# A change to a kernel

A Trainium2 kernel in raw Bass for eight cores. Each change is traced through the code before it is run; then its result is given, and at the end why.

## The inputs

From the reference program:

~~~python
D_MODEL = 1024
BATCH = 16
SEQ = 2048
DEPTH = 2
EPS = 1e-6
POOL_WINDOWS = (2, 4, 8, 16)
POOL_GROUPS = 4
POOL_DH = D_MODEL // 8
POOL_WIDTH = POOL_GROUPS * POOL_DH
CONV_WIDTH = D_MODEL // 2
CONV_K = 3
AB_IN = POOL_WIDTH + 3 * CONV_WIDTH
AB_OUT = POOL_WIDTH + CONV_WIDTH
SGU_CHUNK = 128
SGU_GROUPS = 4
SGU_DH = D_MODEL // 8
SGU_WIDTH = SGU_GROUPS * SGU_DH
SB_HEADS = 8
SB_DH = 64
SB_WIDTH = SB_HEADS * SB_DH
SB_BLOCK = 128
CD_IN = 2 * SGU_WIDTH + 3 * SB_WIDTH
CD_OUT = SGU_WIDTH + SB_WIDTH
D_FF = 4 * D_MODEL
N_AB = (DEPTH + 1) // 2
N_CD = DEPTH // 2
kernel_name = 'hybrid_pool_conv_sgu_stickbreak_trunk'
def setup_inputs(seed: int = 0) -> dict:
    key = jax.random.key(seed)
    ks = jax.random.split(key, 20)
    nrm = jax.random.normal
    f32 = jnp.float32
    res_scale = 1.0 / math.sqrt(2 * DEPTH)
    return {
        'x': nrm(ks[0], (BATCH, SEQ, D_MODEL), f32),
        'mix_norm_g': 1.0 + 0.01 * nrm(ks[1], (DEPTH, D_MODEL), f32),
        'mlp_norm_g': 1.0 + 0.01 * nrm(ks[2], (DEPTH, D_MODEL), f32),
        'ab_w_in': nrm(ks[3], (N_AB, D_MODEL, AB_IN), f32) * D_MODEL ** -0.5,
        'pool_w': nrm(ks[4], (N_AB, POOL_GROUPS, POOL_DH, POOL_DH), f32) * POOL_DH ** -0.5,
        'pool_scale': 1.0 + 0.02 * nrm(ks[5], (N_AB, POOL_GROUPS, POOL_DH), f32),
        'conv_w': nrm(ks[6], (N_AB, CONV_K, CONV_WIDTH), f32) * CONV_K ** -0.5,
        'conv_b': 0.01 * nrm(ks[7], (N_AB, CONV_WIDTH), f32),
        'ab_w_out': nrm(ks[8], (N_AB, AB_OUT, D_MODEL), f32) * AB_OUT ** -0.5 * res_scale,
        'cd_w_in': nrm(ks[9], (N_CD, D_MODEL, CD_IN), f32) * D_MODEL ** -0.5,
        'sgu_norm_g': 1.0 + 0.01 * nrm(ks[10], (N_CD, SGU_WIDTH), f32),
        'sgu_norm_b': 0.01 * nrm(ks[11], (N_CD, SGU_WIDTH), f32),
        'sgu_w': nrm(ks[12], (N_CD, SGU_GROUPS, SGU_CHUNK, SGU_CHUNK), f32) * SGU_CHUNK ** -0.5,
        'sgu_b': 1.0 + 0.01 * nrm(ks[13], (N_CD, SGU_GROUPS, SGU_CHUNK), f32),
        'cd_w_out': nrm(ks[14], (N_CD, CD_OUT, D_MODEL), f32) * CD_OUT ** -0.5 * res_scale,
        'mlp_w1': nrm(ks[15], (DEPTH, D_MODEL, D_FF), f32) * D_MODEL ** -0.5,
        'mlp_w2': nrm(ks[16], (DEPTH, D_FF, D_MODEL), f32) * D_FF ** -0.5 * res_scale,
        'final_norm_g': 1.0 + 0.01 * nrm(ks[17], (D_MODEL,), f32),
    }
~~~

## The kernel

This version passes the check below. Parts that the changes do not touch are left out, as marked.

~~~python
import contextlib
import collections
import numpy as np
import concourse.bass as bass
import concourse.mybir as mybir
from concourse.bass_utils import run_bass_kernel_spmd
F32 = mybir.dt.float32
BF16 = mybir.dt.bfloat16
AF = mybir.ActivationFunctionType
ALU = mybir.AluOpType
NCORES = 8
SEQ = 2048
# ... lines 13 to 19 left out
NV = 5
# ... lines 21 to 28 left out
STAGES = (("F", 0, 0), ("M", 0, 0), ("F", 0, 1), ("M", 0, 1), ("S", 0, 0), ("F", 1, 0), ("M", 1, 0),
          ("F", 1, 1), ("M", 1, 1), ("S", 0, 1), ("S", 1, 0), ("S", 1, 1))
LAST = len(STAGES) - 1
# ... lines 32 to 109 left out
        self.kind, self.s, self.u = STAGES[n]
        self.t, self.i, self.q, self.tick, self.nt, self.hf = t, i, q, tick, nt, hf
        self.bs = self.tn = -1
        self.wts = ()
def w2_order(n):
    first = [(c, t, None) for c in range(4) for t in range(2)] + [(c, 0, None) for c in range(4, 8)]
    if n != LAST:
        return first + [(c, 1, None) for c in range(4, 8)]
    return first + [(c, 1, hf) for hf in range(2) for c in range(4, 8)]
def groups():
    out = []
    tick = 0
# ... lines 122 to 125 left out
    for n, (kind, s, u) in enumerate(STAGES):
# ... lines 127 to 153 left out
        for q in range(2):
# ... lines 155 to 161 left out
            for c, t, hf in ([(c, t, None) for c in range(8) for t in range(2)] if q == 0 else w2_order(n)):
                put(n, k, k - k0, "w2", t, c, q, 2 if hf is None else 1, hf)
# ... lines 164 to 167 left out
    if g.ph in ("xb", "gc", "pa", "gb"):
        return [B_L0IN + g.i * 4 + ("xb", "gc", "pa", "gb").index(g.ph)]
    if g.ph == "out":
        return [(B_L0OUT if l == 0 else B_L1OUT) + g.i]
    if g.ph == "w1":
        return [B_MLP[l] + g.q * 32 + g.i]
    if g.ph == "w2":
        return [B_MLP[l] + g.q * 32 + 16 + g.i * 2 + f for f in range(2)]
    if g.ph == "u":
        return [B_U + g.i]
    if g.ph in ("vv", "v"):
        return [(B_VV if g.ph == "vv" else B_V) + f for f in range(4)]
    return [(B_K if g.ph == "k" else B_Q) + g.i]
def kept_use(b):
    if b >= B_L1OUT:
        return b % 2
    if b >= B_V:
        return 2
    if b >= B_U:
        return 0
    if b >= B_MLP[0]:
        return int(b % 4 == 0 or b >= B_U - 8)
    return int(b >= B_L0OUT or b < 8)
class Visit:
    def __init__(self, v, s, u, tq, a, c, r):
        self.v, self.s, self.u, self.tq, self.a, self.c, self.r = v, s, u, tq, a, c, r
        self.nch = u * 2 + tq + 1
        self.first, self.end = c == self.nch - 1, c == 0
        self.w = [(r + e + 1) * 128 if self.first else 512 for e in range(2)]
        self.tick = None
class Plan:
    def __init__(self):
        self.groups = groups()
        self.by = {}
        self.start = {}
        for g in self.groups:
            self.by[(g.n, g.k)] = g
# ... lines 205 to 210 stand in the diff
        self.banks()
        self.spread()
    def tick_m(self, n, m):
        return self.by[(n, m + (32 if STAGES[n][0] == "F" else 0))].tick
    def gid_m(self, n, m):
        return self.by[(n, m + (32 if STAGES[n][0] == "F" else 0))].gid
    def weights(self):
        pos = 0
        live = {}
        uses = collections.Counter()
        self.loads = []
        self.seen = {}
        for g in self.groups:
            ws = []
            for b in blocks_of(g):
                key = (g.n, b)
                if key not in live:
                    live[key] = pos
                    use = uses[b]
                    uses[b] += 1
                    if use == kept_use(b):
                        self.seen[b] = pos
                    self.loads.append(dict(pos=pos, b=b, slot=pos % RING, first=g.gid, last=g.gid, fresh=use <= kept_use(b),
                                           keep=use == kept_use(b)))
                    pos += 1
                ws.append(live[key])
                self.loads[live[key]]["last"] = g.gid
            g.wts = tuple(ws)
        self.load_at = collections.defaultdict(list)
        for x in self.loads:
            if x["pos"] >= RING:
                old = self.loads[x["pos"] - RING]
                self.load_at[min(old["last"] + (RELOAD if old["keep"] and x["fresh"] else 0), x["first"] - 4)].append(x)
        self.keep_at = collections.defaultdict(list)
        for x in self.loads:
            if x["keep"]:
                self.keep_at[max(x["first"] - KEEP, 0)].append(x)
    def attention(self):
        S = self.start
        spans = {(0, 0): (S[1] + 20, S[3] + 10), (0, 1): (S[3] + 20, S[6] + 5), (1, 0): (S[6] + 20, S[8] + 10), (1, 1): (S[8] + 20, S[11] - 12)}
        rate = np.ones(self.end + 64)
        for g in self.groups:
            if g.ph in ("u", "vv", "v", "k", "q"):
                rate[g.tick] = RATE_M
            elif g.ph in ("xb", "gc", "pa", "gb"):
                rate[g.tick] = RATE_IN
            elif g.m is not None and (g.m < 16 or g.m >= 104):
                rate[g.tick:g.tick + g.nt] = RATE_OUT
            if (g.n in (4, 9) and g.m >= JOIN0) or (g.n == 5 and g.k < JOIN1) or (g.n == 10 and g.m < JOIN1):
                rate[g.tick:g.tick + g.nt] = 0.0
            elif g.n == 5 and g.m is None:
                rate[g.tick] = RATE_IN2
        self.visits = []
        self.qk_at = {}
        self.av_at = {}
        for (s, u), (a0, a1) in spans.items():
            vs = []
            for tq in range(2):
                for a in range(4):
                    for c in range(u * 2 + tq, -1, -1):
                        for r in (0, 2):
                            x = Visit(len(self.visits), s, u, tq, a, c, r)
                            self.visits.append(x)
                            vs.append(x)
            cost = np.array([sum(x.w) / 512.0 + 0.3 for x in vs])
            room = np.cumsum(rate[a0 + 2:a1 - 14])
            at = np.concatenate([[0.0], np.cumsum(cost)[:-1]]) / cost.sum() * room[-1]
# ... lines 278 to 289 stand in the diff
        for x in self.visits:
            for e in range(2):
                it = (x, e)
                self.sig_at[x.tick - 1 + SIG * e].append(it)
                for h in range(2):
                    self.scan_at[x.tick + SCAN + 2 * e + h].append((x, e, h))
                self.cy_at[x.tick + CARRY + 2 * e].append(it)
                self.sub_at[x.tick + SUB + 2 * e].append(it)
                self.tr_at[x.tick + TURN + 2 * e].append(it)
    def carry(self, x, e):
        return (x.v * 2 + e) % NCARRY
    def before(self, x):
        return self.visits[x.v - 2]
    def aux(self):
        self.aux_at = collections.defaultdict(list)
        self.pb_at = collections.defaultdict(list)
        self.norm_at = {}
        for n, (kind, s, u) in enumerate(STAGES):
            T = self.start[n]
            if kind == "F":
                for p in range(8):
                    g = self.by[(n, 4 * p + 2)]
                    off = (3, 4, 5, 5)[3 - g.i]
                    self.pb_at[T + 4 * p + off].append(g)
                    self.aux_at[T + 4 * p + off + 4].append(("map", n, p))
            if kind == "M":
                for i in range(8):
                    self.aux_at[T + (10, 12, 14, 16, 19, 21, 23, 25)[i]].append(("sgu", n, i))
                continue
            self.norm_at[("r2", n, 0)] = self.tick_m(n, R2A)
            self.norm_at[("r2", n, 1)] = self.tick_m(n, R2B)
            if n != LAST:
                self.norm_at[("nrm", n, 0)] = self.tick_m(n, 109) + 1
                self.norm_at[("nrm", n, 1)] = self.start[n + 1] + (JOIN if (kind, STAGES[n + 1][0]) == ("S", "F") else 3)
            else:
                self.norm_at[("nrm", n, 0)] = self.tick_m(n, 111)
                self.norm_at[("half", n, 0)] = self.tick_m(n, 114)
                self.norm_at[("half", n, 1)] = self.end
                self.half_at = {self.end: (0, 0, 8), self.end + 1: (1, 0, 8)}
        self.aux_at[self.tick_m(0, 8)].append(("bias",))
        self.norm_at[("x", 0, 1)] = 6
        self.pre = {}
        for n in (0, 2, 5):
            for t in range(2):
                b = self.mm0[n] + 16 + 60 * t
                self.pre[(n, t)] = b
                self.norm_at[("pre", n, t)] = b + 39
# ... lines 337 to 342 stand in the diff
        for g in self.groups:
            for tick in range(g.tick, g.tick + g.nt):
                for a in self.aux_at.get(tick, ()):
                    self.aux_bs[a] = bs
                    bs += 1
                if tick == g.tick:
                    g.bs = bs
                    bs += 1
            if g.ph in ("w1", "w2"):
                g.tn = tn
                tn += 1
        for a in self.aux_at.get(self.end, ()):
            self.aux_bs[a] = bs
            bs += 1
    def spread(self):
        tab = lambda: collections.defaultdict(list)
        self.sq_at, self.sum_at, self.tree_at, self.mul_at = tab(), tab(), tab(), tab()
        self.xl_at, self.hl_at, self.spill_at, self.out_at, self.ml_at, self.dsp_at = tab(), tab(), tab(), tab(), tab(), tab()
        for n, (kind, s, u) in enumerate(STAGES):
            if kind == "M":
                continue
            for t in range(2):
                for c in range(8):
                    a = self.tick_m(n, 4 + c + 8 * t)
                    self.sq_at[a].append(("r2", n, c, t))
                    if c % 2:
                        self.sum_at[a + 1].append(("r2", n, c // 2, t))
                    if c % 4 == 3:
                        self.tree_at[a + 1].append(("r2", n, c // 4, t))
            for i, (c, t, hf) in enumerate(w2_order(n)):
                if hf is not None:
                    continue
                g = self.by[(n, i + 96 + (32 if kind == "F" else 0))]
                e = g.tick + g.nt - 1
                self.sq_at[e + 1].append(("nrm", n, c, t))
                if c % 2:
                    self.sum_at[e + 1].append(("nrm", n, c // 2, t))
                if kind == "F":
                    self.spill_at[e + 2].append((n, c, t))
            for t in range(2):
# ... lines 383 to 390 stand in the diff
        for c in range(8):
            self.sq_at[XSQ + c // 2].append(("x", 0, c, 1))
        for (n, t), b in self.pre.items():
            for c in range(8):
                self.xl_at[b + 3 * c].append((n, t, 0, c))
                self.sq_at[b + 3 * c + 4].append(("pre", n, c, t))
                if c % 2:
                    self.sum_at[b + 3 * c + 5].append(("pre", n, c // 2, t))
                if c % 4 == 3:
                    self.tree_at[b + 3 * c + 6].append(("pre", n, c // 4, t))
                self.xl_at[b + 36 + 3 * c].append((n, t, 1, c))
                self.mul_at[b + 43 + 3 * c].append(("pre", n, c, t))
        for n in (0, 2, 5, 7):
            for t in range(2):
                for c in range(8):
                    a = self.start[n + 2] - 4 + 2 * (t * 8 + c) if STAGES[n + 2][0] == "F" else self.start[n + 1] + HLOAD + t * 8 + c
                    self.hl_at[a].append((n + 2, c, t))
        for t in range(2):
            for c in range(8):
                self.hl_at[self.start[5] + 6 + 12 * t + c].append((5, c, t))
        for n in (10, 11):
            for t in range(2):
                a = self.norm_at[("nrm", n - 1, t)]
                for c in range(3):
                    self.hl_at[self.tick_m(n - 1, 100) if t == 0 else self.start[n] + 1 + c].append((n, c, t))
# ... lines 416 to 422 stand in the diff
                    self.ml_at[self.start[n - 1] + 25 + 9 * t].append((n, t, None))
                    for a in range(4):
                        self.ml_at[self.start[n - 1] + 30 + 4 * t + a].append((n, t, a))
                else:
# ... lines 427 to 439 stand in the diff
    return "act" if relu_engine(g) == "act" and (g.i % 2 == 0 or not 16 <= g.m < 32) else "pool"
def add_engine(g):
    return "dve" if g.hf is not None or g.q == 1 and g.i == 7 else "pool"
RATE_IN = 0.3
RATE_OUT = 0.6
RATE_M = 0.6
RATE_IN2 = 0.3
JOIN0 = 108
# ... lines 448 to 453 stand in the diff
R2B = 27
KEEP = 2
RELOAD = 0
HLOAD = 8
SCAN = -1
CARRY = 1
SUB = 1
TURN = 3
WARM = 48
FILL0 = 10
FILLX = 2
FILLW = 3
XSQ = 1
MULS = (3, 3)
NEXT_F = {0: 2, 2: 5, 5: 7}
class Quiet:
    def then_inc(self, sem, step):
        return self
    def put(self, *a, **k):
        return self
    matmul = activation = tensor_tensor = tensor_scalar = scalar_tensor_tensor = tensor_tensor_scan = put
    tensor_copy = memset = bn_stats = bn_aggr = dma_start = dma_start_transpose = put
class Lane:
    def __init__(self, marks, eng):
        self.marks, self.eng, self.passed = marks, eng, {}
        self.do = Quiet() if eng is None else eng
    def wait_ge(self, name, value):
        if self.eng is not None and self.passed.get(name, 0) < value:
            self.passed[name] = value
            self.eng.wait_ge(self.marks.sems[name], value)
class Marks:
    def __init__(self):
        self.at, self.count, self.sems = {}, {}, {}
    def inc(self, name, *keys, step=1):
        self.count[name] = self.count.get(name, 0) + step
        for key in keys:
            self.at[key] = (name, self.count[name])
        return self.sems.get(name), step
    def land(self, name, *keys):
        return self.inc(name, *keys, step=16)
    def due(self, *key):
        return self.at.get(key, ("", 0)) if not self.sems else self.at[key]
    def restart(self, sems):
        self.count, self.sems = {}, sems
class Trunk:
    def __init__(self):
        nc = self.nc = bass.Bass("TRN2", target_bir_lowering=False, dynamic_dma_scratch_size=4096)
        self.P = Plan()
        self.marks = Marks()
# ... lines 503 to 515 left out
    def sb(self, name, shape, dt, off=None):
# ... lines 517 to 520 left out
        if off is None:
# ... lines 522 to 527 left out
    def alloc(self):
# ... lines 529 to 551 left out
        self.st6 = sb("st6", [128, NV, 8], F32)
# ... lines 553 to 555 left out
        self.Pr = sb("P", [128, NP, 2, PW], F32)
# ... lines 557 to 577 left out
        self.vt, self.vn = [], []
        for i in range(NV):
            t, o = sb("vt%d" % i, [128, 512], F32, o)
            self.vt.append(t)
            t, o = sb("vn%d" % i, [128, 512], BF16, o)
            self.vn.append(t)
        self.ps = [nc.alloc_psum_tensor("ps%d" % i, [128, 1024], F32) for i in range(4)]
# ... lines 585 to 598 left out
        P = self.P
# ... lines 600 to 603 left out
        P = self.P
# ... lines 605 to 636 left out
    def tensor_program(self, pe):
        P, due, inc = self.P, self.marks.due, self.marks.inc
# ... lines 639 to 647 left out
        for g in P.groups:
            for tick in range(g.tick, g.tick + g.nt):
                for a in P.aux_at.get(tick, ()):
                    self.pe_small(pe, a)
                if tick in P.av_at:
                    self.pe_value(pe, P.av_at[tick])
# ... lines 654 to 656 left out
        for a in P.aux_at.get(P.end, ()):
# ... lines 658 to 661 left out
    def pe_main(self, pe, g, half):
        P, due, inc = self.P, self.marks.due, self.marks.inc
# ... lines 664 to 693 left out
        if g.ph == "w2" and g.hf is not None:
# ... lines 695 to 698 left out
        for f in halves:
# ... lines 700 to 703 left out
            for k in range(8):
                if fine is not None:
# ... lines 706 to 718 left out
    def pe_small(self, pe, a):
        P, due, inc = self.P, self.marks.due, self.marks.inc
# ... lines 721 to 729 left out
        elif a[0] == "sgu":
            pe.wait_ge(*due("vn", a[1], a[2]))
            pe.wait_ge(*due("wmt"))
            for g in range(4):
                gs = slice(g * 128, (g + 1) * 128)
                ins = pe.do.matmul(out[:, gs], lhsT=self.vn[a[2] % NV][:, gs], rhs=self.wmt[:, gs], start=True, stop=True, skip_group_check=True)
# ... lines 736 to 754 left out
    def pe_logits(self, pe, x):
        due, inc = self.marks.due, self.marks.inc
        pe.wait_ge(*due("qT", x.s, x.u, x.a, x.tq))
# ... lines 758 to 760 left out
        for e in range(2):
            il = x.tq * 4 + x.r + e
# ... lines 763 to 767 left out
    def pe_value(self, pe, x):
        due, inc = self.marks.due, self.marks.inc
# ... lines 770 to 777 left out
        av = self.ps[i // 2][:, (i % 2) * 512:(i % 2) * 512 + 512]
        for j in range(4):
            q0 = j * 128 if x.first else 0
            for h in range(2):
                ins = pe.do.matmul(av[h * 64:(h + 1) * 64, q0:512],
# ... lines 783 to 785 left out
    def ao_before(self, x):
        return self.P.ao[(x.s, x.u, x.a, x.tq)] - 1
    def scalar_program(self, act):
        P, due, inc = self.P, self.marks.due, self.marks.inc
        act.wait_ge(*due("cf"))
        act.do.activation(out=self.rtmp[:, 0, 0:1], in_=self.cf[:, 72:73], func=AF.Ln).then_inc(*inc("act_warm", ("act_warm",)))
# ... lines 792 to 799 left out
        for tick in range(P.end, P.end + 10):
            self.act_beside(act, tick)
    def act_main(self, act, g):
        P, due, inc = self.P, self.marks.due, self.marks.inc
# ... lines 804 to 824 left out
        elif g.ph == "out":
            if prev == "M":
                act.wait_ge(*due(*self.last_mm(g.n - 1)))
            elif prev == "S":
# ... lines 829 to 847 left out
        elif g.ph == "w2" and g.hf is not None:
# ... lines 849 to 862 left out
        elif g.ph == "vv":
            if g.i >= NV:
                act.wait_ge(*due("gated", g.n, g.i - NV))
            act.wait_ge(*due(*self.last_mm(g.n - 1)))
            act.wait_ge(*due("mm", g.gid))
            act.do.activation(out=self.vt[g.i % NV][:], in_=ps, func=AF.Gelu).then_inc(
                *inc("act_free", ("free", g.bs), ("vt", g.n, g.i)))
        elif g.ph == "v":
            if g.n == 1:
                act.wait_ge(*due("sbias"))
            elif g.s == 1:
                act.wait_ge(*due("value", max(x.v for x in P.visits if x.s == 0) // 2))
# ... lines 875 to 877 left out
        elif g.ph == "k":
            if g.s == 1:
                act.wait_ge(*due("logits", max(x.v for x in P.visits if x.s == 0)))
# ... lines 881 to 883 left out
        elif g.ph == "q":
            if g.n > 1:
                act.wait_ge(*due("logits", max(x.v for x in P.visits if (x.s, x.u) < (g.s, g.u))))
# ... lines 887 to 890 left out
        due = self.marks.due
# ... lines 892 to 899 left out
    def act_square(self, act, key):
        due, inc = self.marks.due, self.marks.inc
        kind, n, c, t = key
        i, odd = c // 2, c % 2
        P = self.P
        Xf = self.sq_rows(kind)[1]
        for k in SQ_AFTER.get(c, ()):
# ... lines 907 to 927 left out
        act.do.activation(out=Xf[:, SQ[i][odd], t * 256:(t + 1) * 256], in_=src.rearrange("p (a n) -> p a n", a=2),
                       func=AF.Square).then_inc(*inc("act_square", ("sq", kind, n, c, t)))
    def act_norm(self, act, key):
        due, inc = self.marks.due, self.marks.inc
        kind, n, t = key
        P = self.P
        cols = slice(0, 256) if kind == "half" else slice(0, TT)
        ps = self.bank(P.aux_bs[key])[:, cols]
# ... lines 936 to 939 left out
        elif kind in ("nrm", "pre", "half") and key in self.norm_prev:
            act.wait_ge(*due(*self.norm_prev[key]))
        act.wait_ge(*due("small", key))
        act.do.activation(out=m, in_=ps, func=AF.Ln, scale=1.0 / D, bias=self.gcol(60)).then_inc(
            *inc("act_free", ("free", P.aux_bs[key]), ("ln", key)))
        act.wait_ge(*due("ln", key))
        act.do.activation(out=m, in_=m, func=AF.Exp, scale=-1.0 if kind == "r2" else -0.5).then_inc(*inc("act_ms", ("ms", key)))
    def act_beside(self, act, tick):
        P, due, inc = self.P, self.marks.due, self.marks.inc
        for x, e in P.sig_at.get(tick, ()):
# ... lines 950 to 952 left out
        for a in P.aux_at.get(tick, ()):
# ... lines 954 to 960 left out
        for x, e in P.cy_at.get(tick, ()):
# ... lines 962 to 968 left out
        x = P.av_at.get(tick)
        if x is not None and x.end:
            k = P.ao[(x.s, x.u, x.a, x.tq)]
# ... lines 972 to 976 left out
        for key in P.sq_at.get(tick, ()):
            self.act_square(act, key)
        for a in P.aux_at.get(tick + 1, ()):
# ... lines 980 to 982 left out
        due = self.marks.due
# ... lines 984 to 990 left out
        P, due, inc = self.P, self.marks.due, self.marks.inc
# ... lines 992 to 1003 left out
        for tick in range(P.end, P.end + 10):
            self.dve_beside(dve, tick)
    def first_norm(self, dve, c, t):
        due, inc = self.marks.due, self.marks.inc
        dve.wait_ge(*due("ms", ("x", 0, t)))
        dve.wait_ge(*due("small", ("x", 0, t)))
        dve.do.scalar_tensor_tensor(out=self.X1[:, c, self.ts(t)], in0=self.h[:, c, self.ts(t)], scalar=self.gcol(c),
                                 in1=self.ms_of("x", t), op0=ALU.mult, op1=ALU.mult).then_inc(*inc("dve_x", ("x", 0, c, t)))
    def square_sum(self, eng, name, key):
        due, inc = self.marks.due, self.marks.inc
        kind, n, i, t = key
        X, Xf = self.sq_rows(kind)
        hs = slice(t * 256, (t + 1) * 256)
        eng.wait_ge(*due("sq", kind, n, 2 * i, t))
        eng.wait_ge(*due("sq", kind, n, 2 * i + 1, t))
        eng.do.tensor_tensor(out=X[:, SQ[i][2], self.ts(t)].rearrange("p (a n) -> p a n", a=2), in0=Xf[:, SQ[i][0], hs],
                          in1=Xf[:, SQ[i][1], hs], op=ALU.add).then_inc(*inc(name, ("sum", kind, n, i, t)))
    def dve_main(self, dve, g):
        P, due, inc = self.P, self.marks.due, self.marks.inc
        ts = self.ts(g.t)
        ps = self.bank(g.bs)
        p = g.q % 2
        if g.ph == "gc":
            if g.q >= 2:
                dve.wait_ge(*due("conv_set", g.n, g.q - 2))
                dve.wait_ge(*due("halo_out", g.n, g.q - 2))
            dve.wait_ge(*due("halo_in", g.n, g.q))
            dve.wait_ge(*due("y0", g.n, g.q))
            dve.wait_ge(*due("mm", g.gid))
            dve.do.tensor_tensor(out=self.CC[p][:, 2:514], in0=ps, in1=self.CY[p][:], op=ALU.mult).then_inc(
                *inc("dve_free", ("free", g.bs), ("cc", g.n, g.q)))
        elif g.ph == "pa":
            for k in (1, 0):
                dve.wait_ge(*due("y1" if k else "y2", g.n, g.q))
                dve.do.scalar_tensor_tensor(out=self.CY[p][:], in0=self.CC[p][:, k:k + 512], scalar=self.gcol(44 + k * 4 + g.i),
                                         in1=self.CY[p][:], op0=ALU.mult, op1=ALU.add).then_inc(
                    *inc("dve_conv", ("y2" if k else "y3", g.n, g.q)))
        elif g.ph == "gb":
            self.mix_room(dve, g)
            dve.wait_ge(*due("y3", g.n, g.q))
            dve.wait_ge(*due("mm", g.gid))
            dve.do.tensor_tensor(out=self.mix[:, 4 + g.i, ts], in0=ps, in1=self.CY[p][:], op=ALU.mult).then_inc(
# ... lines 1046 to 1051 stand in the diff
                              op=ALU.add).then_inc(*inc("dve_free", ("free", g.bs)))
        elif g.ph == "w1" and relu_engine(g) == "dve":
            if g.tn >= NTMP:
                dve.wait_ge(*due("tmp", g.tn - NTMP))
            dve.wait_ge(*due("mm", g.gid))
            dve.do.tensor_scalar(out=self.tmp[:, g.tn % NTMP, :], in0=ps, scalar1=0.0, scalar2=None, op0=ALU.max).then_inc(
                *inc("dve_free", ("free", g.bs)))
        elif g.ph == "w2":
            cols = slice(0, TT) if g.hf is None else slice(g.hf * 256, g.hf * 256 + 256)
            m = self.tmp[:, g.tn % NTMP, 0:cols.stop - cols.start]
            dve.wait_ge(*due("tmp", g.tn - NTMP))
            dve.wait_ge(*due("ms", ("r2", g.n, g.t)))
            dve.wait_ge(*due("mm", g.gid))
            dve.do.tensor_tensor(out=m, in0=ps[:, 0:cols.stop - cols.start], in1=self.ms[:, g.t, cols], op=ALU.mult).then_inc(
                *inc("dve_free", ("free", g.bs)))
            if add_engine(g) == "dve":
                self.add_back(dve, "dve_h", g)
            if g.hf is not None and g.i % 2:
                i = g.i // 2
                rows = [range(8)[sl][g.hf] for sl in SQ[i][0:2]]
                hs = slice(256, 512)
                dve.wait_ge(*due("hsq", g.i - 1, g.hf))
                dve.wait_ge(*due("hsq", g.i, g.hf))
                if g.hf:
                    dve.wait_ge(*due("sum", "half", g.n, i, 0))
                dve.do.tensor_tensor(out=self.X2[:, SQ[i][2], TT + g.hf * 256:TT + g.hf * 256 + 256], in0=self.X2f[:, rows[0], hs],
                                  in1=self.X2f[:, rows[1], hs], op=ALU.add).then_inc(*inc("dve_sum", ("sum", "half", g.n, i, g.hf)))
    def add_back(self, eng, name, g):
        due, inc = self.marks.due, self.marks.inc
        cols = self.ts(g.t) if g.hf is None else slice(TT + g.hf * 256, TT + g.hf * 256 + 256)
        m = self.tmp[:, g.tn % NTMP, 0:cols.stop - cols.start]
        h = self.h[:, g.i, cols]
        if g.q == 1:
            eng.wait_ge(*due("h1", g.n, g.i, g.t))
        else:
            eng.wait_ge(*due("x2", g.n, g.i, g.t))
            eng.wait_ge(*due("sq", "r2", g.n, g.i, g.t))
        eng.wait_ge(*due("free", g.bs))
        eng.do.tensor_tensor(out=h, in0=m, in1=h, op=ALU.add).then_inc(
            *inc(name, ("tmp", g.tn), (("h1", "h2")[g.q], g.n, g.i, g.t if g.hf is None else 2 + g.hf)))
    def dve_beside(self, dve, tick):
        P, due, inc = self.P, self.marks.due, self.marks.inc
        for key in P.mul_at.get(tick, ()):
            if key[0] == "pre":
                kind, n, c, t = key
# ... lines 1097 to 1099 left out
                dve.do.scalar_tensor_tensor(out=self.X1[:, c, self.ts(t)], in0=self.stg[:, (t * 16 + 8 + c) % 3, :], scalar=self.gcol(c),
                                         in1=self.ms_of("pre", t), op0=ALU.mult, op1=ALU.mult).then_inc(
                    *inc("dve_x", ("x1", NEXT_F[n], c, t)))
                continue
            n, c, t = key
# ... lines 1105 to 1108 left out
            if STAGES[n][0] == "F":
                dve.do.scalar_tensor_tensor(out=self.X2[:, c, self.ts(t)], in0=self.h[:, c, self.ts(t)], scalar=self.gcol(16 + c),
                                         in1=m, op0=ALU.mult, op1=ALU.mult).then_inc(*inc("dve_x", ("xm", n + 1, c, t)))
            else:
# ... lines 1113 to 1120 left out
                dve.do.scalar_tensor_tensor(out=self.out_buf(n, c, t), op0=ALU.mult, op1=ALU.mult, **a).then_inc(
                    *inc("dve_out", ("result", n, c, t)))
        if XSQ <= tick < XSQ + 4:
            self.square_sum(dve, "dve_sum", ("x", 0, tick - XSQ, 1))
        if tick in (6, 7):
            for c in range(8)[4 * tick - 24:4 * tick - 20]:
                self.first_norm(dve, c, 1)
        if tick in P.half_at:
            hf, c0, c1 = P.half_at[tick]
            for c in range(c0, c1):
                dve.wait_ge(*due("ms", ("half", LAST, hf)))
                dve.wait_ge(*due("mm", P.groups[-1].gid - 4 + 4 * hf))
                dve.do.scalar_tensor_tensor(out=self.half_buf(c, hf), scalar=self.gcol(32 + c), op0=ALU.mult,
                                         in0=self.h[:, c, TT + hf * 256:TT + hf * 256 + 256].rearrange("p (a n) -> p a n", a=2),
                                         in1=self.ms_of("half", hf)[:, 0:256].rearrange("p (a n) -> p a n", a=2),
                                         op1=ALU.mult).then_inc(*inc("dve_out", ("result_half", c, hf)))
        self.dve_gating(dve, tick)
        for g in P.pb_at.get(tick, ()):
# ... lines 1139 to 1141 left out
            dve.do.scalar_tensor_tensor(out=self.PB[p][:], in0=self.PS[p][:, 16:528], scalar=1.0 / w, in1=self.PA[p][:, 16:528],
                                     op0=ALU.mult, op1=ALU.subtract).then_inc(
                *inc("dve_diff", ("diff0", g.n, g.q), *([] if g.u == 0 and g.t == 0 else [("diff", g.n, g.q)])))
        for x, e, h in P.scan_at.get(tick, ()):
            self.dve_scan(dve, x, e, h)
    def dve_scan(self, dve, x, e, h):
        P, due, inc = self.P, self.marks.due, self.marks.inc
        w = x.w[e]
        it = x.v * 2 + e
        pr = self.Pr[:, it % NP]
        if h == 0:
            if it >= NP:
                dve.wait_ge(*due("sub", it - NP))
                y = P.visits[(it - NP) // 2]
                if not y.end:
                    dve.wait_ge(*due("carry", y.v, (it - NP) % 2))
            if x.first:
                dve.do.memset(pr[:, :, w:w + 1], 1.0).then_inc(*inc("dve_edge", ("edge", it)))
            else:
                b = P.before(x)
                dve.wait_ge(*due("carry", b.v, e))
                dve.do.tensor_copy(out=pr[:, :, w:w + 1],
                                in_=self.cry[:, P.carry(b, e), :].rearrange("p (h o) -> p h o", o=1)).then_inc(
                    *inc("dve_edge", ("edge", it)))
        low = self.cb[:, 768 - w:768] if x.first else self.cb[:, 128:128 + w]
        init = 1.0 if x.first else self.cry[:, P.carry(P.before(x), e), h:h + 1]
        dve.wait_ge(*due("sigmoid", x.v, e))
        dve.wait_ge(*due("cb"))
        dve.do.tensor_tensor_scan(out=pr[:, h, 0:w][:, ::-1], data0=self.ps[e][:, h * 512:h * 512 + w][:, ::-1],
                               data1=low[:, ::-1], initial=init, op0=ALU.mult, op1=ALU.max).then_inc(
            *inc("dve_scan", ("scan", x.v, e, h)))
    def dve_gating(self, dve, tick):
        P, due, inc = self.P, self.marks.due, self.marks.inc
        g = self.vv_of.get(tick - 1)
        if g is not None:
            v = g.i % NV
            dve.wait_ge(*due("vt", g.n, g.i))
# ... lines 1179 to 1190 stand in the diff
                for k in range(4):
                    gs = slice(k * 128, (k + 1) * 128)
                    dve.do.scalar_tensor_tensor(out=self.sbias[:, gs], in0=self.bank(P.aux_bs[a])[:, gs], scalar=self.gcol(68 + k),
                                             in1=self.sgst[:, 1024 + k * 128:1152 + k * 128], op0=ALU.mult, op1=ALU.add).then_inc(
                        *inc("dve_free", ("free", P.aux_bs[a]), ("sbias",)))
            if a[0] == "sgu":
                n, i = a[1:]
                v, t = i % NV, i // 4
                ps = self.bank(P.aux_bs[a])
                dve.wait_ge(*due("sbias"))
                dve.wait_ge(*due("small", a))
                for k in range(4):
                    gs = slice(k * 128, (k + 1) * 128)
                    dve.do.scalar_tensor_tensor(out=self.vt[v][:, gs], in0=ps[:, gs], scalar=self.gcol(64 + k), in1=self.sbias[:, gs],
                                             op0=ALU.mult, op1=ALU.add).then_inc(
                        *inc("dve_free", ("free", P.aux_bs[a]), ("sv", n, i)))
                for k in range(4):
                    dve.wait_ge(*due("u", n, k, t))
                dve.wait_ge(*due("sv", n, i))
# ... lines 1210 to 1215 stand in the diff
                *inc("dve_const", ("wmt",)))
    def gpsimd_program(self, pool):
        P, due, inc, land = self.P, self.marks.due, self.marks.inc, self.marks.land
        for x in P.loads[0:RING]:
            if x["pos"] < 3:
                pool.wait_ge(*due("h_in", 0, (1, 4, 7)[x["pos"]], 0))
            if x["pos"] == 6:
                self.pool_edge(pool, P.groups[0])
                pool.wait_ge(*due("h_in", 0, 4, 1))
            self.load_fresh(pool, x)
            if x["pos"] == 3:
                pool.do.dma_start(out=self.cb[:, 640:1280], in_=self.cb_d).then_inc(*land("dma_cb", ("cb",)))
        for g in P.groups:
            for tick in range(g.tick, g.tick + g.nt):
# ... lines 1230 to 1235 stand in the diff
        land = self.marks.land
        pool.do.dma_start(out=self.ring[:, x["slot"], :], in_=self.wblk[x["b"]]).then_inc(
            *land("dma_fresh%d" % x["slot"], ("ring", x["pos"])))
    def pool_main(self, pool, g):
        P, due, inc = self.P, self.marks.due, self.marks.inc
        p = g.q % 2
        if g.ph == "xb":
            if g.q == 0 and g.n:
                self.pool_edge(pool, g)
        elif g.ph == "pa":
            self.pool_window(pool, g)
        elif g.ph == "w1" and square_engine(g) == "pool":
            F, r = self.ff(g.i)
            m = self.tmp[:, g.tn % NTMP, :]
            self.ff_room(pool, g)
            pool.wait_ge(*due("free", g.bs))
            pool.do.tensor_tensor(out=F[:, r, self.ts(g.t)], in0=m, in1=m, op=ALU.mult).then_inc(
# ... lines 1253 to 1258 stand in the diff
                if P.loads[x["pos"] - RING]["keep"]:
                    pool.wait_ge(*due("kept", x["pos"] - RING))
                self.load_fresh(pool, x)
    def pool_edge(self, pool, g):
        due, inc = self.marks.due, self.marks.inc
        old = self.before_pair(g.n, g.q)
        C = self.CC[g.q % 2]
        if g.q >= 2:
            pool.wait_ge(*due("conv_set", g.n, g.q - 2))
            pool.wait_ge(*due("halo_out", g.n, g.q - 2))
        elif g.n:
            pool.wait_ge(*due("gated", g.n - 1, 7) if STAGES[g.n - 1][0] == "M" else due(*self.last_mm(g.n - 1)))
        if old is None:
            pool.do.memset(C[:, 0:2], 0.0).then_inc(*inc("pool_halo", ("halo_in", g.n, g.q)))
        else:
            pool.wait_ge(*due("halo_out", *old))
            pool.do.tensor_copy(out=C[:, 0:2], in_=self.haloC[:, g.i, :]).then_inc(*inc("pool_halo", ("halo_in", g.n, g.q)))
    def pool_window(self, pool, g):
        due, inc = self.marks.due, self.marks.inc
        p, pg = g.q % 2, 3 - g.i
        A, S1, tmp = self.PA[p], self.PS[p], self.rtmp[:, p, :]
        old = self.before_pair(g.n, g.q)
        w = 2 ** (pg + 1)
        pool.wait_ge(*due("cc", g.n, g.q))
        if old is not None:
            pool.wait_ge(*due("halo_in", g.n, g.q))
        pool.do.tensor_copy(out=self.haloC[:, g.i, :], in_=self.CC[p][:, 512:514]).then_inc(*inc("pool_halo", ("halo_out", g.n, g.q)))
        if g.q < 7:
            self.pool_edge(pool, self.P.by[(g.n, 4 * (g.q + 1))])
        pool.wait_ge(*due("pa", g.n, g.q))
        if old is None:
            pool.do.memset(A[:, 0:16], 0.0).then_inc(*inc("pool_halo", ("edge_in", g.n, g.q)))
        else:
            pool.wait_ge(*due("edge_out", *old))
            pool.do.tensor_copy(out=A[:, 0:16], in_=self.haloA[:, pg, :]).then_inc(*inc("pool_halo", ("edge_in", g.n, g.q)))
        pool.wait_ge(*due("edge_in", g.n, g.q))
        pool.do.tensor_copy(out=self.haloA[:, pg, :], in_=A[:, 512:528]).then_inc(*inc("pool_halo", ("edge_out", g.n, g.q)))
# ... lines 1296 to 1298 left out
        while d < w:
# ... lines 1300 to 1308 left out
        if seq0:
# ... lines 1310 to 1312 left out
            pool.do.tensor_tensor(out=tmp, in0=S1[:, 16:32], in1=self.cf[:, 80 + pg * 16:96 + pg * 16], op=ALU.mult).then_inc(
                *inc("pool_window", ("window", g.n, g.q)))
    def pool_beside(self, pool, tick):
        P, due, inc = self.P, self.marks.due, self.marks.inc
        for x, e in P.sub_at.get(tick, ()):
# ... lines 1318 to 1326 left out
            pool.do.tensor_tensor(out=self.Wq[:, q, 0:2 * w].rearrange("p (j h n) -> p h j n", h=2, n=128),
                               in0=pr[:, :, 1:w + 1].rearrange("p h (j n) -> p h j n", n=128),
                               in1=pr[:, :, 0:w].rearrange("p h (j n) -> p h j n", n=128), op=ALU.subtract).then_inc(
                *inc("pool_sub", ("sub", it)))
        g = self.vv_of.get(tick - 1)
        if g is not None:
            r = self.st6[:, g.i % NV, 7:8]
# ... lines 1334 to 1336 left out
            pool.do.tensor_tensor(out=r, in0=r, in1=self.gcol(61), op=ALU.pow).then_inc(*inc("pool_rstd", ("rstd", g.n, g.i)))
        for g in P.pb_at.get(tick, ()):
            if g.u == 0 and g.t == 0:
# ... lines 1340 to 1342 left out
                pool.do.tensor_tensor(out=self.PB[p][:, 0:16], in0=self.rtmp[:, p, :], in1=self.PA[p][:, 16:32],
                                   op=ALU.subtract).then_inc(*inc("pool_window", ("diff", g.n, g.q)))
        for key in P.sum_at.get(tick, ()):
            self.square_sum(pool, "pool_sum", key)
        for kind, n, i, t in P.tree_at.get(tick, ()):
# ... lines 1348 to 1354 left out
    def sync_program(self, sp):
        P, due, land = self.P, self.marks.due, self.marks.land
        sp.do.dma_start(out=self.cf[:], in_=self.cf_d).then_inc(*land("dma_cf", ("cf",)))
# ... lines 1358 to 1366 left out
        for tick in range(P.end, P.end + 10):
            self.sp_beside(sp, tick)
        for key in self.results:
            sp.wait_ge(*due(*key))
    def load_h(self, sp, n, c, t):
        kind, s, u = STAGES[n]
        src = (self.xT if kind == "F" else self.hsp)[s, c * 128:(c + 1) * 128, self.gs(u, t)]
        sp.do.dma_start(out=self.staged(n, c, t), in_=src.rearrange("p (a n) -> p a n", a=2)).then_inc(
            *self.marks.land("dma_h%d_%d" % (c, t), ("h_in", n, c, t)))
    def sp_weights(self, sp, g):
        P, due, land = self.P, self.marks.due, self.marks.land
        for x in P.keep_at.get(g.gid, ()):
# ... lines 1379 to 1381 left out
        for x in P.load_at.get(g.gid, ()):
# ... lines 1383 to 1389 left out
    def sp_beside(self, sp, tick):
        P, due, land = self.P, self.marks.due, self.marks.land
        for x, e in P.tr_at.get(tick, ()):
# ... lines 1393 to 1400 left out
        for x in P.dsp_at.get(tick, ()):
            k = P.ao[(x.s, x.u, x.a, x.tq)]
            sp.wait_ge(*due("ao", k))
            sp.do.dma_start(out=self.dspl[x.s, x.a, :, self.gs(x.u, x.tq)], in_=self.ao[:, k % 2, :]).then_inc(
                *land("dma_ao%d" % (k % 2), ("ao_out", k)))
        for n, c, t in P.out_at.get(tick, ()):
            kind, s, u = STAGES[n]
            sp.wait_ge(*due("result", n, c, t))
            sp.do.dma_start(out=self.oT[s, c * 128:(c + 1) * 128, self.gs(u, t)].rearrange("p (a n) -> p a n", a=2),
                         in_=self.out_buf(n, c, t)).then_inc(*land("dma_out%d_%d" % (c, t), ("stored", n, c, t)))
        for n, c, t in P.hl_at.get(tick, ()):
# ... lines 1412 to 1424 left out
            else:
                sp.wait_ge(*due("result", n - 1, c, t))
            if kind == "S":
                sp.wait_ge(*due("spilled", *self.spill_of(n), c, t))
            self.load_h(sp, n, c, t)
        for n, c, t in P.spill_at.get(tick, ()):
# ... lines 1431 to 1434 left out
        for n, t, way, c in P.xl_at.get(tick, ()):
# ... lines 1436 to 1448 left out
        m = self.c_tick.get(tick)
        if m is not None:
# ... lines 1451 to 1456 left out
        for n, t, a in P.ml_at.get(tick, ()):
# ... lines 1458 to 1465 left out
            if a is None:
# ... lines 1467 to 1474 left out
        if tick in P.half_at:
            hf, c0, c1 = P.half_at[tick]
            kind, s, u = STAGES[LAST]
# ... lines 1478 to 1484 left out
        kind, s, u = STAGES[n]
        return (next(k for k in range(len(STAGES)) if STAGES[k] == ("F", s, u)),)
    def tables(self):
        P = self.P
        self.vv_of = {g.tick: g for g in P.groups if g.ph == "vv"}
        self.bias_tick = next(t for t, xs in P.aux_at.items() if ("bias",) in xs)
        self.c_tick = {P.start[n] + 19 + 9 * t: (n, t) for n in range(len(STAGES)) if STAGES[n][0] == "M" for t in range(2)}
        self.norm_prev = {("nrm", 0, 0): ("x", 0, 7, 0), ("pre", 0, 0): ("x", 0, 7, 1), ("half", LAST, 0): ("result", LAST, 7, 0)}
        order = [k for k in sorted(P.norm_at, key=P.norm_at.get) if k[0] == "nrm"]
        for a, b in zip(order, order[1:]):
            self.norm_prev[b] = ("xm", a[1] + 1, 7, a[2]) if STAGES[a[1]][0] == "F" else ("result", a[1], 7, a[2])
        order = [k for k in sorted(P.norm_at, key=P.norm_at.get) if k[0] == "pre"]
        for a, b in zip(order, order[1:]):
            self.norm_prev[b] = ("x1", NEXT_F[a[1]], 7, a[2])
        self.results = [("stored", n, c, t) for n, (kind, s, u) in enumerate(STAGES) if kind == "S" for c in range(8) for t in range(2)
                        if (n, t) != (LAST, 1)] + [("stored_half", c, hf) for c in range(8) for hf in range(2)]
    def build(self):
        nc, marks = self.nc, self.marks
# ... lines 1503 to 1534 left out
~~~

## The check

Each version is built for the chip and then run in the instruction-level simulator with its race detector on. The run must end, and the outputs must be finite and agree with the reference within bounds. A version can fail by a data race, a semaphore race, a deadlock, NaN or inf, wrong values, a read of memory that it has not written, or a refusal by the build. The simulator fills memory that was never written with NaN and refuses most reads of bytes that still belong to an earlier tile. The race detector takes semaphore waits and drains, with what follows from them, as order. Queue order serves between TensorE's matmuls and transposes, except in the row-tile case below; on another engine it does not order a compute instruction's write after an earlier compute instruction's read, whatever the distance. It also counts as data races, when nothing orders them, two engines on one PSUM bank and 32-partition quadrant, reads included; two matmuls from different row tiles of one tiling mode into one bank and quadrant; and two Pool instructions in which different Q7 cores both read or both write the same 16 partitions, the cores being counted from each operand's start partition. A wait on an engine's compute instruction covers its earlier compute instructions. Most reads of SBUF or PSUM bytes last written under another tensor's name are refused, padding included.

## Change 1, to the kernel above

~~~diff
--- before.py
+++ after.py
@@ -205,6 +205,7 @@
             self.start.setdefault(g.n, g.tick)
         self.end = self.groups[-1].tick + self.groups[-1].nt
         self.mm0 = {n: self.by[(n, 0 if STAGES[n][0] == "S" else 32)].tick for n in range(len(STAGES)) if STAGES[n][0] != "M"}
+        self.norm_gap = {self.tick_m(n, R2A) for n in self.mm0}
         self.weights()
         self.attention()
         self.aux()
@@ -278,12 +279,19 @@
             t = a0
             for x, r in zip(vs, at):
                 t = max(t, a0 + 2 + int(np.searchsorted(room, r, side="right" if r else "left")))
+                if t - 1 in self.norm_gap:
+                    t += 1
                 x.tick = t
                 t += GAP if min(x.w) > 300 else GAP - 1
+        ticks = [x.tick for x in self.visits]
         for x in self.visits:
             self.qk_at[x.tick] = x
             if x.r == 2:
-                self.av_at[x.tick + AVLAG] = x
+                at = [t for t in ticks if x.tick + AVLAG - AVEARLY <= t <= x.tick + AVLAG + AVLATE and t not in self.av_at]
+                x.av = min(at, key=lambda t: abs(t - x.tick - AVLAG)) if at else x.tick + AVLAG
+                while x.av in self.av_at:
+                    x.av += 1
+                self.av_at[x.av] = x
         assert len(self.qk_at) == len(self.visits) and len(self.av_at) * 2 == len(self.visits)
         at = collections.defaultdict(list)
         self.sig_at, self.scan_at, self.cy_at, self.sub_at, self.tr_at = (collections.defaultdict(list) for i in range(5))
@@ -337,6 +345,8 @@
         for key, tick in self.norm_at.items():
             self.aux_at[tick].append(key)
         assert max(len(x) for x in self.aux_at.values()) <= 2
+    def place(self, n, c):
+        return (c + 3) % 8 if n in (9, 10) else c
     def banks(self):
         self.aux_bs = {("warm",): 0, ("x", 0, 0): 1}
         bs, tn = 2, 0
@@ -383,8 +393,8 @@
                 a = self.norm_at.get(("nrm", n, t))
                 if a is None:
                     continue
-                for c in range(8):
-                    b = a + 1 + (c if n == 4 and t == 1 else c // (MULS[t] if kind == "S" and n != LAST else 3))
+                for c in sorted(range(8), key=lambda c: self.place(n, c)):
+                    b = a + 1 + (c if n == 4 and t == 1 else self.place(n, c) // (MULS[t] if kind == "S" and n != LAST else 3))
                     self.mul_at[b].append((n, c, t))
                     if kind == "S":
                         self.out_at[b + 1].append((n, c, t))
@@ -416,7 +426,7 @@
                 for c in (3, 4):
                     self.hl_at[a + 2].append((n, c, t))
                 for c in (5, 6, 7):
-                    self.hl_at[a + 2 + c // MULS[t]].append((n, c, t))
+                    self.hl_at[a + 2 + self.place(n - 1, c) // MULS[t]].append((n, c, t))
         for n in (4, 9, 10, 11):
             for t in range(2):
                 if n in (4, 9):
@@ -427,13 +437,13 @@
                     self.ml_at[self.tick_m(n - 1, 20 + 2 * t)].append((n, t, None))
                     for a in range(4):
                         s, u = STAGES[n][1:]
-                        av = max(x.tick + AVLAG for x in self.visits if (x.s, x.u, x.a, x.tq) == (s, u, a, t))
+                        av = max(x.av for x in self.visits if (x.s, x.u, x.a, x.tq) == (s, u, a, t) and x.r == 2)
                         self.ml_at[max(self.tick_m(n - 1, 24 + 4 * t + a), av + 5)].append((n, t, a))
         self.ao = {}
         for x in self.visits:
             if x.end and x.r == 2:
                 self.ao[(x.s, x.u, x.a, x.tq)] = len(self.ao)
-                self.dsp_at[x.tick + AVLAG + 1].append(x)
+                self.dsp_at[x.av + 1].append(x)
 def relu_engine(g):
     return "dve" if g.q == 0 and g.m in (22, 23) else "act"
 def square_engine(g):
@@ -448,6 +458,8 @@
 JOIN1 = 10
 GAP = 5
 AVLAG = 15
+AVEARLY = 2
+AVLATE = 3
 SIG = 0
 JOIN = 6
 R2A = 26
@@ -1046,6 +1058,8 @@
                 *inc("dve_free", ("free", g.bs), ("conv", g.n, g.i, g.t), ("conv_set", g.n, g.q)))
         elif g.ph == "out":
             dve.wait_ge(*due("h_in", g.n, g.i, g.t))
+            if g.n in (10, 11):
+                dve.wait_ge(*due("result", g.n - 1, g.i, g.t))
             dve.wait_ge(*due("mm", g.gid))
             dve.do.tensor_tensor(out=self.h[:, g.i, ts].rearrange("p (a n) -> p a n", a=2),
                               in0=ps.rearrange("p (a n) -> p a n", a=2), in1=self.staged(g.n, g.i, g.t),
@@ -1179,12 +1193,6 @@
             dve.do.bn_stats(out=self.st6[:, v, 0:6], in_=self.vt[v][:]).then_inc(*inc("dve_st", ("bn", g.n, g.i)))
             dve.wait_ge(*due("bn", g.n, g.i))
             dve.do.bn_aggr(out=self.st6[:, v, 6:8], in_=self.st6[:, v, 0:6]).then_inc(*inc("dve_st", ("var", g.n, g.i)))
-        g = self.vv_of.get(tick - 2)
-        if g is not None:
-            v = g.i % NV
-            dve.wait_ge(*due("rstd", g.n, g.i))
-            dve.do.tensor_scalar(out=self.vn[v][:], in0=self.vt[v][:], scalar1=self.st6[:, v, 6:7], scalar2=self.st6[:, v, 7:8],
-                              op0=ALU.subtract, op1=ALU.mult).then_inc(*inc("dve_vn", ("vn", g.n, g.i)))
         for a in P.aux_at.get(tick, ()):
             if a[0] == "bias":
                 dve.wait_ge(*due("small", a))
@@ -1210,6 +1218,12 @@
                 ns = slice(i * 128, (i + 1) * 128)
                 dve.do.tensor_tensor(out=self.mix[:, 0:4, ns], in0=self.vt[v][:].rearrange("p (g t) -> p g t", g=4),
                                   in1=self.mix[:, 0:4, ns], op=ALU.mult).then_inc(*inc("dve_gate", ("gated", n, i)))
+        g = self.vv_of.get(tick - 2)
+        if g is not None:
+            v = g.i % NV
+            dve.wait_ge(*due("rstd", g.n, g.i))
+            dve.do.tensor_scalar(out=self.vn[v][:], in0=self.vt[v][:], scalar1=self.st6[:, v, 6:7], scalar2=self.st6[:, v, 7:8],
+                              op0=ALU.subtract, op1=ALU.mult).then_inc(*inc("dve_vn", ("vn", g.n, g.i)))
         if tick == self.bias_tick - 2:
             dve.wait_ge(*due("sg"))
             dve.do.tensor_tensor(out=self.wmt[:], in0=self.sgst[:, 0:512], in1=self.sgst[:, 512:1024], op=ALU.mult).then_inc(
@@ -1230,6 +1244,7 @@
                 if tick == g.tick + g.nt - 1:
                     self.pool_main(pool, g)
                 self.pool_beside(pool, tick)
+            self.pool_loads(pool, g)
         for tick in range(P.end, P.end + 10):
             self.pool_beside(pool, tick)
     def load_fresh(self, pool, x):
@@ -1253,6 +1268,8 @@
                 *inc("pool_ff", ("ff", g.n, g.q, g.i, g.t), ("tmp", g.tn)))
         elif g.ph == "w2" and add_engine(g) == "pool":
             self.add_back(pool, "pool_h", g)
+    def pool_loads(self, pool, g):
+        P, due = self.P, self.marks.due
         for x in P.load_at.get(g.gid, ()):
             if x["fresh"]:
                 pool.wait_ge(*due("mm", P.loads[x["pos"] - RING]["last"]))
~~~

### Trace

1. Hunks in order.
- `norm_gap`: a set holding `tick_m(n, R2A)` for each F and S stage.
- `attention`: a visit tick steps off `norm_gap + 1`; a value product goes to `x.av` instead of `x.tick + AVLAG`.
- `place`: rotates c by 3 for n = 9 and 10.
- `spread`: result ticks, output stores and the h loads of c = 5, 6, 7 follow `place`; `ml_at` and `dsp_at` follow `x.av`.
- Constants: `AVEARLY`, `AVLATE`.
- `out` on DVE: a new wait on `result` of stage n-1.
- `dve_gating`: the `vn` block moves behind the bias/sgu loop.
- Pool: the fresh-load loop becomes `pool_loads`, run after the tick loop.

2. `norm_gap` legality. It runs after `self.by` is filled, and `mm0` holds only F and S stages, so `tick_m(n, 26)` looks up key 26 or 58. R2A is a module global read at call time. Shifting t by one keeps `t = max(t, ...)` monotone, and each visit is at least GAP-1 = 4 ticks after the previous one in its span. The `qk_at` assert checks distinctness. Scan, carry, sub and turn ticks are all relative to x.tick, so the whole chain moves together.

3. Placement of `x.av`. Take r = 2 visits at ticks 100 and 109, the closest case (a gap of 5, then one of 4). The targets are 115 and 124; the windows are 113..118 and 122..127. The windows do not meet, so the value order stays the visit order unless the `while` pushes one far, and it only steps past occupied ticks. Does every visit get exactly one value? `t not in self.av_at` plus the `while` gives distinct keys, and the assert `len(self.av_at) * 2 == len(self.visits)` holds.

4. Readers of the old formula. `act_beside` uses `P.av_at.get(tick)`, so it moves along. `dsp_at[x.av + 1]` follows. `ml_at` takes `max(x.av ...)` with the added filter `x.r == 2`; without it r = 0 visits would lack `.av`. The reload at av + 5 remains behind the spill at av + 1. No printed use of `x.tick + AVLAG` remains outside the placement.

5. Can a value up to 3 ticks later deadlock? The slot waits for transposed blocks (lines 1393 to 1400 and 770 to 777) are left out, so the slot count cannot be tested. Value waits are on data made around x.tick + 3 to + 8, well before x.tick + 13, so an early placement finds its producers issued. For `v` of stage 6, ACT waits on the last s = 0 value. That visit is at about S[6] - 9 at the latest, hence its value at about S[6] + 9 instead of S[6] + 6. The tick of the first `v` group is left out; nothing printed puts it earlier.

6. The `vn` move. Chain: ACT gelu writes `vt`, `bn_stats` at vv + 1, Pool `rstd` at vv + 1, DVE `vn` at vv + 2, PE `sgu` waits on `vn`, DVE gating waits on `small`. Could DVE now wait on `small` of sgu i before its own `vn` i? Only if sgu i sits at vv_i + 2 or earlier. The M group order is left out, but bounds exist: ACT for i >= 5 waits on `gated` i-5, and `bn_stats` of i comes before the sgu loop in its tick. So vv5 + 1 > 10, vv6 + 1 > 12 and vv7 + 1 > 14, else the passing version would hang. With sgu ticks 10, 12, 14, 16, 19, 21, 23, 25 and five slots, a lag of about ten ticks fits (vv_i near 2i). That is an inference, not a proof; it leaves vn 0 near T + 2 against sgu 0 at T + 10.

7. Memory order of the same move. `vn` i overwrites slot i % 5, last read by PE for sgu i-5. DVE waited on `small` of sgu i-5 before gating it, and gelu i itself waits on `gated` i-5, so that read is complete. The gating write `self.vt[v][:, gs]` comes after `vn` read vt through vn, PE, `small`. The `rstd` wait travelled with the block.

8. Result order for n = 9, 10. With MULS = 3: c = 5, 6, 7 at a + 1; 0, 1, 2 at a + 2; 3, 4 at a + 3. `sorted` by place issues 5, 6, 7, 0, 1, 2, 3, 4. Stores follow at b + 1. But `norm_prev[b]` still names `("result", a[1], 7, a[2])`, and c = 7 is now third, not last. Does the next norm overwrite the ms rows while results 0..4 still read them?

9. Pair (9,0) to (9,1). w2 groups span two ticks, so tick_m(9,109) = T-6 with T = start[10], a = T-5, and results run at T-4, T-3, T-2. The next Ln waits on `small` of (nrm, 9, 1), which needs the sum of all eight t = 1 squares, among them c = 7 behind `h2`. `add_engine` gives q = 1, i = 7 to DVE: the group of m = 111 spans T-2..T-1, so its add is issued around T-1, after the results at T-2 if main work runs on the group's last tick, as it visibly does on Pool. A wait on that DVE increment covers the earlier DVE results, so Ln is ordered behind all eight. The weakened key is backed by this chain.

10. Pair (9,1) to (10,0): results at T+4..T+6; the next Ln is about a stage later and depends on DVE `out` and w2 work issued after them. Likewise (10,1) to (11,0). The `half` entry uses n = 11, which `place` leaves unrotated.

11. The new DVE wait. `out` of n = 10, 11 overwrites `self.h[:, g.i, ts]`, which the result of n-1 reads. The square schedule (`4 + c + 8 * t`) points to out of (c, t) at m = c + 8t: t = 0 results end at T-2, before T; t = 1 results end at T+6, before T+8. Keys ("result", 9 or 10, c, t) exist for all c and t, since only (LAST, 1) is handled otherwise. So the wait looks back on its own queue, closing the write after read.

12. h loads. c = 5, 6, 7 now load at a + 2, one tick behind their results at a + 1, with `sp.wait_ge(*due("result", n - 1, c, t))` in the printed branch. c = 3, 4 stay at a + 2 while their results move to a + 3. If SP waits on these results it stalls one tick; weights are requested at least four groups ahead, so DVE can still reach a + 3. Which bytes `staged` shares with `out_buf`, and the other wait branches (lines 1412 to 1424), are left out.

13. `pool_loads`. The same waits (`mm` of the old last group, `kept`) come after the tick's `pool_beside`, once per group. The sub at x.tick + 1 + 2e needs scans at most of x.tick + 2e, so the added work needs nothing from this load, due four groups ahead. `P` and `due` are rebound in the new method.

14. Weighing. No printed line gives a certain fault. The riskiest access is the next norm's write of ms against results 0..4 behind the stale c = 7 key; `return "dve" if g.hf is not None or g.q == 1 and g.i == 7 else "pool"` closes it through `h2`. The remaining doubts are a race in the unseen staging aliases and a hang over unseen slot counts, the race ranking first. The forecast is a pass.

Verdict before the run: it passes the check (chance of passing: 71 in 100).

### Result

The version passed the check.

## Why change 1 passed

A near version failed with a data race:

~~~text
RaceCondition: Single-core race (core 0)
WRITE(h_43) without proper synchronization with prior op READ(h_43) which is DVE instruction #1721, but this WRITE is only synchronized with DVE instructions through #1720.
[cut]
~~~

From that version to this one:

~~~diff
--- before.py
+++ after.py
@@ -1059,4 +1059,6 @@
         elif g.ph == "out":
             dve.wait_ge(*due("h_in", g.n, g.i, g.t))
+            if g.n in (10, 11):
+                dve.wait_ge(*due("result", g.n - 1, g.i, g.t))
             dve.wait_ge(*due("mm", g.gid))
             dve.do.tensor_tensor(out=self.h[:, g.i, ts].rearrange("p (a n) -> p a n", a=2),
~~~

The easiest place to break is the write of `self.h[:, g.i, ts]` by the `out` group of stage 10 or 11. The result `scalar_tensor_tensor` of the stage before still reads those bytes on the same engine. `place` turns the result order of n = 9 and 10 into 5, 6, 7, 0, 1, 2, 3, 4.

The rule, given with the check, is that on an engine other than TensorE queue order does not order a compute instruction's write after an earlier compute instruction's read. A wait on an engine's compute instruction does cover its earlier compute ones.

With c = 7 issued last, any wait reaching that result covered all eight reads. With c = 7 third, such a wait covers only c = 5, 6 and 7, and the reads of c = 0 to 4 each come one tick later than before. The printed lines do not show which wait protected the passing kernel. Nor does `h_in` help every tile. For t = 0 the loads of c = 0, 1, 2 are placed at `self.tick_m(n - 1, 100)`, before the results.

The near version differs only by lacking `dve.wait_ge(*due("result", g.n - 1, g.i, g.t))`. Its message fits: DVE was covered through #1720, while the read was #1721, the next instruction. The message does not say which result #1721 was, nor what #1720 was; the DVE loop that would tell is left out. The added line names exactly the read of the tile being overwritten, and that result is issued earlier, so the wait is met.

The trace in hindsight. Step 11 decided it: `self.h` is overwritten where the result of n-1 reads it, and the new wait is what closes it. Step 8 recounts correctly: c = 5, 6, 7 at a + 1, then 0, 1, 2 at a + 2, then 3, 4 at a + 3, so c = 7 is third.

Step 14 ranked the `ms` rows as the riskiest access, while the near run broke on `h`; step 11 had already closed that. Step 12 did not mention that `h_in` of c = 0, 1, 2 can precede the results, so `h_in` cannot be relied on to order the writes of those tiles.

Steps 5, 6, 9, 10, 11 and 12 lean partly on left-out lines or inferred ticks. The pass settles their doubts about a hang or a staging race for the simulator only; the chip was not run.

To carry over. When a change reorders instructions on VectorE, find every wait that names the formerly last one. Check that each buffer those instructions read still has a wait covering its own read before it is rewritten, even on the same engine.
